# A change to a kernel

A Trainium2 kernel in Tile. Each change is traced through the code before it is run; then its result is given, and at the end why.

## The inputs

From the reference program:

~~~python
D_MODEL = 2048
BATCH = 1
SEQ = 512
DEPTH = 1
A_HEADS = 8
A_KV_HEADS = 2
A_HEAD_DIM = 128
IDX_HEADS = 16
IDX_DIM = 64
TOPK_MAX = 256
M_HEADS = 8
M_Q_LORA = 512
M_KV_LORA = 256
M_NOPE = 128
M_ROPE = 64
M_V = 128
D_FF = 5632
CONV_W = 3
ROPE_THETA = 500000.0
ROT_FRACTION = 4
EPS = 1e-6
Q_BLOCK = 128
N_ADA = 6
IN_SIZES = (A_HEADS * A_HEAD_DIM, A_KV_HEADS * A_HEAD_DIM, A_KV_HEADS * A_HEAD_DIM,
            IDX_HEADS * IDX_DIM, IDX_DIM, IDX_HEADS,
            M_Q_LORA, M_KV_LORA, M_ROPE,
            D_MODEL, D_MODEL)
IN_DIM = sum(IN_SIZES)
IDX_W_SCALE = (IDX_HEADS * IDX_DIM) ** -0.5
kernel_name = 'hybrid_dsa_mla_convffn_adaln'
_drawn_inputs = setup_inputs
def setup_inputs(seed: int = 0) -> dict:
    key = jax.random.key(seed)
    ks = jax.random.split(key, 24)
    f32 = jnp.float32
    def nrm(k, shape, scale):
        return jax.random.normal(k, shape, f32) * scale
    def gain(k, shape):
        return 1.0 + 0.02 * jax.random.normal(k, shape, f32)
    L, D = DEPTH, D_MODEL
    x = nrm(ks[0], (BATCH, SEQ, D), 1.0)
    c = nrm(ks[1], (BATCH, D), 1.0)
    offset = jax.random.randint(ks[2], (BATCH, 1), 0, 1024, dtype=jnp.int32)
    positions = (jnp.arange(SEQ, dtype=jnp.int32)[None, :] + offset).astype(jnp.int32)
    return {
        'x': x,
        'c': c,
        'positions': positions,
        'g_attn': gain(ks[3], (L, D)),
        'g_ffn': gain(ks[4], (L, D)),
        'w_ada': nrm(ks[5], (L, D, N_ADA * D), 0.5 * D ** -0.5),
        'b_ada': nrm(ks[6], (L, N_ADA * D), 0.01),
        'w_in': nrm(ks[7], (L, D, IN_DIM), D ** -0.5),
        'g_qa': gain(ks[8], (L, A_HEAD_DIM)),
        'g_ka': gain(ks[9], (L, A_HEAD_DIM)),
        'g_mq_lat': gain(ks[10], (L, M_Q_LORA)),
        'w_mq_up': nrm(ks[11], (L, M_Q_LORA, M_HEADS * (M_NOPE + M_ROPE)), M_Q_LORA ** -0.5),
        'g_mkv_lat': gain(ks[12], (L, M_KV_LORA)),
        'w_mkv_up': nrm(ks[13], (L, M_KV_LORA, M_HEADS * (M_NOPE + M_V)), M_KV_LORA ** -0.5),
        'g_qm': gain(ks[14], (L, M_NOPE + M_ROPE)),
        'g_km': gain(ks[15], (L, M_NOPE + M_ROPE)),
        'w_pa': nrm(ks[16], (L, A_HEADS * A_HEAD_DIM, D), (A_HEADS * A_HEAD_DIM) ** -0.5),
        'w_pb': nrm(ks[17], (L, M_HEADS * M_V, D), (M_HEADS * M_V) ** -0.5),
        'w_o': nrm(ks[18], (L, D, D), D ** -0.5),
        'w_up': nrm(ks[19], (L, D, 2 * D_FF), D ** -0.5),
        'w_conv': nrm(ks[20], (L, CONV_W, 2 * D_FF), CONV_W ** -0.5),
        'b_conv': nrm(ks[21], (L, 2 * D_FF), 0.01),
        'w_down': nrm(ks[22], (L, D_FF, D), D_FF ** -0.5),
    }
def setup_inputs(seed=0):
    import zlib
    import numpy as np
    out = dict(_drawn_inputs(seed))
    spreads = {}
    factors = {'g_attn': 8.0,
     'g_ffn': 8.0,
     'b_ada': 6.117,
     'g_qa': 8.0,
     'g_ka': 8.0,
     'g_mq_lat': 8.0,
     'w_mq_up': 2.819,
     'g_mkv_lat': 8.0,
     'g_qm': 8.0,
     'g_km': 8.0,
     'b_conv': 33.7}
    for name, (base, spread) in spreads.items():
        noise = np.random.default_rng([zlib.crc32(name.encode()), seed]).standard_normal(out[name].shape)
        drawn = base * np.exp(spread * noise) if base else spread * noise
        out[name] = jnp.asarray(drawn.astype(out[name].dtype))
    for name, factor in factors.items():
        out[name] = (out[name] * factor).astype(out[name].dtype)
    return out
~~~

## The kernel

This version passes the check below. Parts that the changes do not touch are left out, as marked.

~~~python
import math
from collections import deque
from contextlib import ExitStack, nullcontext
import concourse.bass as bass
import concourse.tile as tile
from concourse import mybir
from concourse.masks import make_identity
from concourse._compat import with_exitstack
F32 = mybir.dt.float32
F32R = mybir.dt.float32r
BF = mybir.dt.bfloat16
I32 = mybir.dt.int32
AF = mybir.ActivationFunctionType
ALU = mybir.AluOpType
AX = mybir.AxisListType
P = 128
T = 512
D = 2048
KD = D // P
EPS = 1e-6
NEG = -1e30
THETA = 500000.0
C_QA, C_KA, C_QI, C_KI = 0, 1024, 1536, 2560
C_MQ, C_MKV, C_GA, C_GB = 2640, 3152, 3472, 5520
DFF = 5632
@with_exitstack
def trunk_layer_kernel(
    ctx: ExitStack,
    tc: tile.TileContext,
    x, c, positions, g_attn, g_ffn, w_ada, b_ada, w_in, w_gs, g_qa, g_ka, g_mq_lat, w_mq_up,
    g_mkv_lat, w_mkv_up, g_qm, g_km, w_pa, w_pb, w_o, w_up, w_ups, w_conv, b_conv, w_downs,
    out,
    n_slots=81,
    PRI=4000,
    GP=3,
    U1=4,
    U2=10,
    PLAN="A0 A1|A2 A3|B0 B1 B2 B3|A4 A5 A6 A7|B4 B5 B6 B7|A8 A9 A10 A11|B8 B9 B10 B11|A12 A13 A14 A15 B12 B13 B14 B15",
    TS=0.36,
    TP=1.25,
    TB=1.25,
    TO=1.25,
    HG=2,
    AFT=(-1,),
    HPRI=400,
    PEU=((2, 5, 8, 11, 14),) + ((),) * 7,
    WU=(50, 20),
    DH=(5, 6, 6, 5),
    LATE=(36, 44),
    HOLD=21,
):
    nc = tc.nc
    V, A, G, PE, SP = nc.vector, nc.scalar, nc.gpsimd, nc.tensor, nc.sync
    pool = ctx.enter_context(tc.tile_pool(name="main", bufs=1))
    sm = ctx.enter_context(tc.tile_pool(name="small", bufs=6))
    psum = ctx.enter_context(tc.tile_pool(name="psum", bufs=1, space=bass.MemoryType.PSUM))
    dram = ctx.enter_context(tc.tile_pool(name="scratch", bufs=1, space=bass.MemoryType.DRAM))
    cur = [None] * n_slots
    free = deque(range(n_slots))
    held = {}
    clock = [0]
    rested = [0] * n_slots
    def get(dt=F32):
        i = min(free, key=lambda n: rested[n])
        free.remove(i)
        if cur[i] is None or cur[i].dtype != dt:
            cur[i] = pool.tile([P, T], dt, name=f"slot{i}", tag=f"slot{i}")
        held[id(cur[i])] = i
        return cur[i]
    def getr():
        return get(F32R)
    def put(*ts, lag=2):
        for t in ts:
            i = held.pop(id(t))
            rested[i] = clock[0] + lag
            free.append(i)
    bank = [psum.tile([P, T], F32, name=f"bank{i}") for i in range(8)]
    WR, WS = 5 * 1104, 6 * 1104
    wraw = pool.tile([P, WR], F32, name="raw")
    whl = pool.tile([P, WS], F32R, name="whl")
    hi_b, lo_b, rawq, raw_at = [], [], deque(), []
    cnt = {"wt": 0, "half": 0, "at": 0}
    def weight_bufs(nr, nh, w):
        assert nr * w <= WR and 2 * nh * w <= WS and len(rawq) == len(raw_at)
        age = [[i for i, t in enumerate(rawq) if t is b[0]][0] for b in raw_at]
        def freed(x):
            return max([a for a, (_, lo, hi) in zip(age, raw_at) if lo < x + w and x < hi], default=0)
        raw_at[:] = [(wraw[:, i * w:(i + 1) * w], i * w, (i + 1) * w) for i in sorted(range(nr), key=lambda i: freed(i * w))]
        rawq.clear()
        rawq.extend(b[0] for b in raw_at)
        hi_b[:] = [whl[:, 2 * i * w:(2 * i + 1) * w] for i in range(nh)]
        lo_b[:] = [whl[:, (2 * i + 1) * w:(2 * i + 2) * w] for i in range(nh)]
        cnt["wt"] = 0
    weight_bufs(5, 3, 1104)
    def r32(ap):
        return ap.bitcast(F32)
    def wtile(src, k0, kg, c0, n, pri=PRI, more=None, behind=None):
        i = cnt["wt"] % len(hi_b)
        cnt["wt"] += 1
        raw = rawq.popleft()
        w = kg * n
        if more:
            w += more[1]
        hi, lo = hi_b[i][:, :w], lo_b[i][:, :w]
        with tc.high_priority(offset=pri):
            SP.dma_start(raw[:, :kg * n].rearrange("p (k n) -> p k n", k=kg),
                         src[k0 * P:(k0 + kg) * P, c0:c0 + n].rearrange("(k p) n -> p k n", p=P))
            if more:
                SP.dma_start(raw[:, n:w], src[k0 * P:(k0 + 1) * P, more[0]:more[0] + more[1]])
            with tc.issue_after(behind.ins) if behind else nullcontext():
                A.activation(hi, raw[:, :w], AF.Copy)
                V.tensor_tensor(lo, raw[:, :w], r32(hi), ALU.subtract)
        rawq.append(raw)
        if more:
            return hi, lo
        return (hi.rearrange("p (k n) -> p k n", k=kg), lo.rearrange("p (k n) -> p k n", k=kg))
    def split(dst_hi, dst_lo, src):
        A.activation(dst_hi, src, AF.Copy)
        V.tensor_tensor(dst_lo, src, r32(dst_hi), ALU.subtract)
    def mm3(o, lh, ll, rh, rl, first, last):
        PE.matmul(o, lh, rh, start=first, stop=False)
        PE.matmul(o, lh, rl, start=False, stop=False)
        PE.matmul(o, ll, rh, start=False, stop=last)
    def lin_fm(*a, tick=None, **k):
        for _ in lin_steps(*a, **k):
            if tick:
                tick()
    def lin_steps(src, c0, act, K, banks, evac, M=4):
        kn = 8 // M
        for kg in range(0, K, kn):
            wh, wl = wtile(src, kg, kn, c0, M * P)
            for m in range(M):
                ms = slice(m * P, (m + 1) * P)
                for i in range(kn):
                    k = kg + i
                    ah, al = act[k]
                    mm3(banks[m], wh[:, i, ms], wl[:, i, ms], ah, al, k == 0, k == K - 1)
                if kg + kn == K:
                    evac(m, banks[m])
            yield None
    def lin_tm(src, c0, n, act, K, banks, evac, k0=0, tick=None):
        for kg in range(0, K, 2):
            wh, wl = wtile(src, k0 + kg, 2, c0, n)
            for tb in range(4):
                ts = slice(tb * P, (tb + 1) * P)
                for i in range(2):
# ... lines 147 to 154 left out
    def half():
        cnt["half"] += 1
        return bank[4:8] if cnt["half"] % 2 == 0 else bank[0:4]
    ident = pool.tile([P, P], F32, name="ident")
    make_identity(nc, ident)
    ones = pool.tile([P, 1], F32, name="ones")
    V.memset(ones, 1.0)
    ones_r = pool.tile([P, P], F32R, name="ones_r")
    A.activation(ones_r, ones.to_broadcast([P, P]), AF.Copy)
    mhalf = pool.tile([P, 4], F32, name="mhalf")
    G.memset(mhalf, -0.5)
    def load_x():
        xs = [[get() for cs in range(4)] for tb in range(4)]
        for tb in range(4):
            for cs in range(4):
                SP.dma_start(xs[tb][cs], x[tb * P:(tb + 1) * P, cs * 512:(cs + 1) * 512])
        return xs
    def rows(ap):
        return ap.rearrange("o (j p) -> (o j) p", p=P)
# ... lines 174 to 189 left out
    def late_loads():
        SP.dma_start(posi, rows(positions))
        for j in range(3):
            SP.dma_start(v2[0:88, j * P:(j + 1) * P], rows(w_conv[j:j + 1, :]))
        SP.dma_start(v2[0:88, 3 * P:4 * P], rows(b_conv))
        SP.dma_start(grow[:, 0:32], g_qa[:, 0:32].to_broadcast([P, 32]))
        SP.dma_start(grow[:, 32:64], g_ka[:, 0:32].to_broadcast([P, 32]))
        SP.dma_start(grow[:, 64:128], g_qm[:, P:192].to_broadcast([P, 64]))
        SP.dma_start(grow[:, 128:192], g_km[:, P:192].to_broadcast([P, 64]))
    col1 = pool.tile([P, P], F32, name="col1")
    col2 = pool.tile([P, 26], F32, name="col2")
    c_act = pool.tile([P, KD], F32, name="c_act")
# ... lines 202 to 204 left out
    Z = zslot[:, 0:256].bitcast(BF)
    G.memset(Z, 0.0)
    G.affine_select(out=Z[:, 384:512], in_=Z[:, 384:512], compare_op=ALU.is_ge, fill=NEG,
                    base=0, pattern=[[-1, P]], channel_multiplier=1)
    def rsqrt_mean(dst, ss, n, w):
        v = sm.tile([P, w], F32, name="rsm")
        V.tensor_scalar(v, ss, 1.0 / n, EPS, op0=ALU.mult, op1=ALU.add)
        G.tensor_tensor(dst, v, mhalf[:, :w], ALU.pow)
    def keep_warm(n):
        for _ in range(n):
            PE.matmul(bank[6][:, 0:P], r32(ones_r), r32(ones_r), start=True, stop=True)
    keep_warm(WU[0])
    ssx = pool.tile([P, 16], F32, name="ssx")
    rstd = pool.tile([P, 4], F32, name="rstd")
    junk, junk2 = get(), get()
    for tb in range(4):
# ... lines 221 to 226 left out
        ssr = sm.tile([P, 1], F32, name="ss1")
        V.tensor_reduce(ssr, ssx[:, tb * 4:tb * 4 + 4], axis=AX.X, op=ALU.add)
        rsqrt_mean(rstd[:, tb:tb + 1], ssr, D, 1)
        for q in range(4):
            if tb > 1 and q % 2:
                A.activation(xs[tb][q], xs[tb][q], AF.Copy, scale=rstd[:, tb:tb + 1])
            else:
                V.tensor_scalar(xs[tb][q], xs[tb][q], rstd[:, tb:tb + 1], None, op0=ALU.mult)
    put(junk, junk2)
    def bcast_rows(cols, b):
        t = get()
        for tb in range(4):
            PE.matmul(b[:, tb * P:(tb + 1) * P], cols[:, tb:tb + 1].to_broadcast([P, P]), ident,
                      start=True, stop=True)
        V.tensor_copy(t, b)
        return t
# ... lines 243 to 249 left out
    for ks in (range(0, 7), range(7, 14), range(14, KD)):
# ... lines 251 to 254 left out
        for k in ks:
            t = get()
            A.activation(t, bank[k % 7], AF.Copy)
            xT.append(t)
    for r in xs:
        put(*r)
    mod = pool.tile([P, 96], F32, name="mod")
    s_a = pool.tile([P, KD], F32, name="s_a")
    s_f = pool.tile([P, KD], F32, name="s_f")
    def mod_cols(dst, ps, bcol):
        V.tensor_tensor(dst, ps, bcol, ALU.add)
# ... lines 266 to 271 left out
    def ada_units(g, ks):
        acc = accs[g % 2]
        for k in ks:
# ... lines 275 to 279 left out
            if on_pe:
                for q in range(4):
                    PE.matmul(bank[7][:, g * 4 + q:g * 4 + q + 1], raw[:, q * P:(q + 1) * P],
                              c_act[:, k:k + 1], start=g == 0 and k == PEU[0][0] and q == 0,
                              stop=False, skip_group_check=True)
            else:
                with tc.issue_after(cols0[g - 1].ins) if g in (1, 2) else nullcontext():
                    if k == 0:
                        V.tensor_scalar(acc, raw, c_act[:, k:k + 1], None, op0=ALU.mult)
# ... lines 289 to 292 left out
    def ada_sum(g):
        for q in range(4):
            PE.matmul(bank[7][:, g * 4 + q:g * 4 + q + 1], accs[g % 2][:, q * P:(q + 1) * P], ones,
                      start=False, stop=q == 3, skip_group_check=True)
    def ada_cols(g):
        mb = bank[7][:, g * 4:g * 4 + 4]
        mod_cols(mod[:, 2 * g:2 * g + 2], mb[:, 0:2], col1[:, 2 * g:2 * g + 2])
        mod_cols(mod[:, 16 + 2 * g:18 + 2 * g], mb[:, 2:4], col1[:, 16 + 2 * g:18 + 2 * g])
        cols0.append(V.scalar_tensor_tensor(s_a[:, 2 * g:2 * g + 2], mod[:, 16 + 2 * g:18 + 2 * g], 1.0,
                                            col1[:, 96 + 2 * g:98 + 2 * g], op0=ALU.add, op1=ALU.mult))
    part = {"A": [None] * 7, "B": [None] * 7}
    def quarter_k(j, w):
        name, k = items[j]
        wh, wl = w
        hh, hl = h[k]
        first = j == 0 or items[j - 1][0] != name
        last = j + 1 == len(items) or items[j + 1][0] != name
        if first:
            seg0[0] = k
        seg = seg0[0]
        def fin(i, b, r=P):
            if last:
                if not seg:
                    part[name][i] = get()
                t = part[name][i][0:r]
                if seg:
                    V.tensor_tensor(t, t, b, ALU.add)
                elif i % 2:
                    V.tensor_copy(t, b)
                else:
                    A.activation(t, b, AF.Copy)
# ... lines 324 to 346 left out
    seg0 = [0]
    def prefetch(i, behind=None):
        if i < len(items) and i not in ws:
            name, k = items[i]
            if name == "A":
                hi, lo = wtile(w_in, k, 1, C_QI, 1104, pri=0, behind=behind)
                ws[i] = hi[:, 0], lo[:, 0]
            else:
                ws[i] = wtile(w_in, k, 1, C_KA, 512, pri=0, more=(C_GA, 384))
    def mod_tiles(g):
        with tc.high_priority(offset=HPRI) if g < 2 else nullcontext():
            ada_cols(g)
            for k in (2 * g, 2 * g + 1):
                hi, lo, t = getr(), getr(), ht[k % 2]
                A.activation(t, xT[k], AF.Identity, bias=mod[:, k:k + 1], scale=s_a[:, k:k + 1])
                A.activation(hi, t, AF.Copy)
                last_h[0] = V.tensor_tensor(lo, t, r32(hi), ALU.subtract)
                h.append((hi, lo))
                put(xT[k])
# ... lines 366 to 401 left out
    wcv = pool.tile([P, 4, 88], F32, name="wcv")
# ... lines 403 to 409 left out
    pos_c = pool.tile([P, 4], F32, name="pos_c")
    V.tensor_copy(pos_c, bank[7][:, 256:260])
    NF = 56
# ... lines 413 to 423 left out
    MAGIC = 12582912.0
    TWO_PI = 2.0 * math.pi
# ... lines 426 to 428 left out
    V.tensor_scalar(nn, nn, MAGIC, None, op0=ALU.add)
# ... lines 430 to 432 left out
    PIC = 3.1415925
# ... lines 434 to 464 left out
    def rope(t3, H, rot, name, tb):
        h = rot // 2
        tmp = sm.tile([P, 2, H, rot], F32, name="ropetmp", bufs=2)
        a, b = tmp[:, 0], tmp[:, 1]
        cr = tabs[name][:, tb, 0, :]
        sr = tabs[name][:, tb, 1, :]
        V.tensor_tensor(a, t3[:, :, 0:rot], cr[:, None, :].to_broadcast([P, H, rot]), ALU.mult)
        V.tensor_tensor(b[:, :, 0:h], t3[:, :, h:rot], sr[:, None, 0:h].to_broadcast([P, H, h]), ALU.mult)
        V.tensor_tensor(b[:, :, h:rot], t3[:, :, 0:h], sr[:, None, h:rot].to_broadcast([P, H, h]), ALU.mult)
        V.tensor_tensor(t3[:, :, 0:rot], a, b, ALU.add)
    AT = bank[4:8]
    MM = bank[0:4]
    def at_bank():
        cnt["at"] += 1
        return AT[cnt["at"] % 4]
# ... lines 480 to 482 left out
    wi = pool.tile([P, 4, 16], F32, name="wi")
# ... lines 484 to 502 left out
    for tb in range(1, 4):
        S = (tb + 1) * P
# ... lines 505 to 532 left out
        m8 = sm.tile([P, 8], F32, name="m8")
        wk = rl[0]
        src = acc
# ... lines 536 to 542 left out
        cgt = sm.tile([P, 1], F32, name="cgt")
        V.tensor_scalar(gt, acc[:, :S], thr, None, op0=ALU.is_gt)
        V.tensor_reduce(cgt, gt, axis=AX.X, op=ALU.add)
# ... lines 546 to 549 left out
        V.scalar_tensor_tensor(pre, pre, cgt, eq, op0=ALU.is_le, op1=ALU.mult)
# ... lines 551 to 558 left out
    def head_ss(dst, src3, i):
        n, d = src3.shape[1], src3.shape[2]
        t = sq[i % 2][:, :n * d].rearrange("p (n d) -> p n d", n=n)
        A.activation(t, src3, AF.Square)
        V.tensor_reduce(dst, t, axis=AX.X, op=ALU.add)
    nsc_a = pool.tile([P, 4, 8], F32, name="nsc_a")
# ... lines 565 to 567 left out
    for tb in range(4):
        t = kva[tb]
        k3 = t[:, 0:256].rearrange("p (n d) -> p n d", n=2)
        ss = sm.tile([P, 2], F32, name="ss2")
        head_ss(ss, k3, tb)
        r = sm.tile([P, 2], F32, name="rs2")
# ... lines 574 to 580 left out
        A.activation(kaT[g], b, AF.Copy, scale=gk_col)
    def ev_qa(cb):
        def ev(tb, b):
# ... lines 584 to 586 left out
            ss = sm.tile([P, 4], F32, name="ss4")
            head_ss(ss, q3, tb)
            n = nsc_a[:, tb, cb * 4:cb * 4 + 4]
            r = sm.tile([P, 4], F32, name="rs4")
# ... lines 591 to 604 left out
    def attend_bufs():
        att["p"] = [get() for _ in range(5)]
        att["t"] = [get() for _ in range(5)]
        att["o"] = [getr() for _ in range(4)]
    def attend_free(kinds="pto"):
        for k in kinds:
            put(*att[k])
    def quad(bufs, i):
        a, b = bufs[2 * i], bufs[2 * i + 1]
        return {3: a, 2: b[:, 128:512], 1: bufs[4][:, i * 256:(i + 1) * 256], 0: b[:, 0:128]}
    hcount = [0]
    def attend(*a):
        attend_pv(*attend_p(*a))
    def attend_p(qk, maskf, nsc, vf, dh, dl):
# ... lines 619 to 621 left out
        for qb in (3, 2, 1, 0):
            S = (qb + 1) * P
# ... lines 624 to 626 left out
            mn = sm.tile([P, 1], F32, name="mn")
            su = sm.tile([P, 1], F32, name="su")
            ri = sm.tile([P, 1], F32, name="ri")
# ... lines 630 to 654 left out
    oa_d = [(dram.tile([P, T], F32R, name=f"oah{i}"), dram.tile([P, T], F32R, name=f"oal{i}")) for i in range(8)]
    ob_d = [(dram.tile([P, T], F32R, name=f"obh{i}"), dram.tile([P, T], F32R, name=f"obl{i}")) for i in range(6)]
# ... lines 657 to 661 left out
    def ada_stream():
        for n, cb in enumerate(ada_blocks):
            assert len(pend) < 3
            acc = ada_acc[n % 3]
            for kp in range(8):
                if ada_in_slots[0]:
                    ts = [ada_ring.popleft(), ada_ring.popleft()] if ada_ring else [get(), get()]
                    for i in range(2):
                        k = kp * 2 + i
                        SP.dma_start(ts[i], w_ada[k * P:(k + 1) * P, cb * 512:(cb + 1) * 512])
                else:
                    raw = rawq.popleft()
                    t = raw[:, 0:1024].rearrange("p (k n) -> p k n", k=2)
                    SP.dma_start(t, w_ada[kp * 2 * P:(kp + 1) * 2 * P, cb * 512:(cb + 1) * 512]
# ... lines 676 to 684 left out
                if ada_ring_on[0]:
                    ada_ring.extend(ts)
                elif ada_in_slots[0]:
                    put(*ts)
                else:
                    rawq.append(raw)
                yield None
            pend.append((cb, acc))
            done[0] += 1
    pend = []
# ... lines 695 to 698 left out
    def ticker(rate, fb=None):
        def tick():
            credit[0] += rate
            while credit[0] >= 1.0:
                credit[0] -= 1.0
                next(stream, None)
                age[0] = age[0] + 1 if pend else 0
                if fb and age[0] > 3:
                    flush_cols(fb())
        return tick
    gtr_d = {cb: dram.tile([P, T], F32, name=f"gtr{cb}") for cb in (8, 9, 10, 11)}
    def flush_cols(b):
        while pend:
            cb, acc = pend.pop(0)
            hi, lo = getr(), getr()
            split(hi, lo, acc)
            PE.matmul(b, ones_r, hi, start=True, stop=False)
            PE.matmul(b, ones_r, lo, start=False, stop=True)
            put(hi, lo)
            if cb in gtr_d:
                A.activation(acc, b, AF.Copy)
                G.dma_start(gtr_d[cb], acc)
            else:
# ... lines 722 to 724 left out
                s4 = sm.tile([P, 4], F32, name="ss4")
                V.tensor_reduce(s4, a3, axis=AX.X, op=ALU.add)
                mod_cols(mod[:, cb * 4:cb * 4 + 4], s4, col1[:, cb * 4:cb * 4 + 4])
    def gate_row(t, cb):
        G.dma_start(t, gtr_d[cb])
        G.dma_start(t, b_ada[0:1, cb * 512:(cb + 1) * 512].to_broadcast([P, T]), accum_op=ALU.add)
    def reload(d):
        pairs = []
        for dh, dl in d:
            th, tl = getr(), getr()
            G.dma_start(th, dh)
            G.dma_start(tl, dl)
            pairs.append((th, tl))
        return pairs
    last = {}
    gate_d = [dram.tile([P, T], F32, name=f"gate{k}") for k in range(2 * KD)]
# ... lines 741 to 743 left out
    def ev_store(dst, j0):
        def ev(m, b):
            t = gst[m % 2]
            if m % 2:
                V.tensor_copy(t, b)
            else:
                A.activation(t, b, AF.Copy)
            last["store"] = G.dma_start(dst[j0 + m], t)
        return ev
    krot = pool.tile([P, 4, 64], F32, name="krot")
    ss_kr = pool.tile([P, 4], F32, name="ss_kr")
    kvT = [(getr(), getr()) for _ in range(2)]
    gmq, gmkv = col2[:, 16:20], col2[:, 20:22]
    def lat_rows(t, n, i):
        ss = sm.tile([P, 1], F32, name="ss1")
        A.activation(sq[i % 2][:, :n], t[:, :n], AF.Square, accum_out=ss)
        r = sm.tile([P, 1], F32, name="rs1")
        rsqrt_mean(r, ss, n, 1)
        V.tensor_scalar(t[:, :n], t[:, :n], r, None, op0=ALU.mult)
    def lat_T(ts, dst, gcol, k0=0):
        for k, (hi, lo) in enumerate(dst, k0):
            b = at_bank()
            for tb in range(4):
                PE.transpose(b[:, tb * P:(tb + 1) * P], ts[tb][:, k * P:(k + 1) * P], ident)
            A.activation(hi, b, AF.Copy, scale=gcol[:, k:k + 1])
            V.scalar_tensor_tensor(lo, b, gcol[:, k:k + 1], r32(hi), op0=ALU.mult, op1=ALU.subtract)
    ml = [get() for _ in range(4)]
    def ev_mkv(tb, b):
        t = ml[tb]
        A.activation(t[:, :320], b, AF.Copy)
        lat_rows(t, 256, tb)
        A.activation(sq[tb % 2][:, 0:64], t[:, 256:320], AF.Square, accum_out=ss_kr[:, tb:tb + 1])
        V.tensor_copy(krot[:, tb], t[:, 256:320])
        rope(krot[:, tb:tb + 1, :], 1, 64, "km", tb)
# ... lines 778 to 781 left out
    def ev_mq(tb, b):
        A.activation(ml2[tb], b, AF.Copy)
        lat_rows(ml2[tb], 512, tb)
    lin_tm(w_in, C_MQ, 512, h, KD, MM, ev_mq)
    mq_d = [(dram.tile([P, T], F32R, name=f"mqh{i}"), dram.tile([P, T], F32R, name=f"mql{i}")) for i in range(4)]
    for k, (dh, dl) in enumerate(mq_d):
        hi, lo = getr(), getr()
# ... lines 789 to 793 left out
    def gate_steps():
        for n in list(range(GP)) + [7]:
            j0 = 3 + n * 4
            yield from lin_steps(w_in, C_GA + j0 * P, h, KD, MM, ev_store(gate_d, j0), M=1 if n == 7 else 4)
    gates = gate_steps()
    tick = ticker(1, at_bank)
    def fill(n, ticks=0):
        for _ in range(n):
            if next(gates, 0) == 0:
                break
            for _ in range(ticks):
                tick()
    attend_bufs()
    ada_in_slots[0] = True
    prev = None
    for hd in range(9):
        if hd < 8:
            g = hd // 4
            def qk(o, qb, S, hd=hd, g=g):
                PE.matmul(o[:, :S], qaT[qb, g][:, (hd % 4) * P:(hd % 4 + 1) * P], kaT[g][:, :S], start=True, stop=True)
            state = attend_p(qk, lambda qb: mask[qb], lambda qb, hd=hd: nsc_a[:, qb, hd:hd + 1],
                             lambda kc, g=g: kva[kc][:, 256 + g * P:256 + (g + 1) * P], *oa_d[hd])
        fill(1, 1)
        if prev:
# ... lines 818 to 827 left out
    HT = T // 2
    KH = KD // 2
    WN = KH * P
    def sums(ts, n):
        return [tuple(x[:, (k % 2) * HT:(k % 2 + 1) * HT] for x in ts[n][k // 2]) for k in range(KH)]
    def quarter(act, k0, c0):
        return [(act[k0 + k][0][:, c0:c0 + HT], act[k0 + k][1][:, c0:c0 + HT]) for k in range(KH)]
    def operands(act, ts):
        return (quarter(act, 0, 0), quarter(act, KH, 0), quarter(act, KH, HT)) + tuple(sums(ts, n) for n in range(4))
    def sum_tiles(raw, ts):
        for n in range(4):
            hi, lo = getr(), getr()
            split(hi, lo, raw[n])
            ts[n].append((hi, lo))
            put(raw[n])
    class Pair:
        def __init__(self, rs, load, fin, K=KH, scale=None):
            self.rs, self.load, self.fin, self.K, self.scale = rs, load, fin, K, scale
    def seven(work, pairs_of_banks, hook=None, AHEAD=2, ring=None):
        def pair_steps(n, p):
            bx, by = pairs_of_banks[n % len(pairs_of_banks)]
            X, Y, Z = bx[:, :HT], by[:, :HT], by[:, HT:]
            L, E = {}, {}
            W = p.K * P
            g1, g2 = p.scale or (None, None)
            r11, r21, r22, t1, t2, t3, t4 = p.rs
            def done(t):
                rawq.append(t)
            def load(blk):
                t = rawq.popleft()
                SP.dma_start(t[:, :W], p.load(blk))
                return t
            def hilo(t):
                i = cnt["wt"] % len(hi_b)
                cnt["wt"] += 1
                hi, lo = hi_b[i][:, :W], lo_b[i][:, :W]
                split(hi, lo, t[:, :W])
                return hi, lo
            def comb(o, a, b, op):
                V.tensor_tensor(o[:, :W], a[:, :W], b[:, :W], op)
            def copy(o, b, g):
                if g is not None:
                    A.activation(o, b, AF.Copy, scale=g)
                else:
                    A.activation(o, b, AF.Copy)
            def plus(o, b, g):
                if g is not None:
                    V.scalar_tensor_tensor(o, b, g, o, op0=ALU.mult, op1=ALU.add)
                else:
                    V.tensor_tensor(o, b, o, ALU.add)
            def p1():
                L[11] = load(0)
                L[21] = load(1)
                return hilo(L[11])
            def p7():
                s3 = rawq.pop()
                comb(s3, L[21], L[11], ALU.subtract)
                r = hilo(s3)
                done(s3)
                L[22] = load(3)
                return r
            def p6():
                comb(L[21], L[21], L[22], ALU.add)
                comb(L[11], L[21], L[11], ALU.subtract)
                r = hilo(L[11])
                L[12] = load(2)
                return r
            def p2():
                return hilo(L[12])
            def p5():
                r = hilo(L[21])
                comb(L[12], L[12], L[11], ALU.subtract)
                done(L[11])
                done(L[21])
                return r
            def p4():
                r = hilo(L[22])
                done(L[22])
                return r
            def p3():
                r = hilo(L[12])
                done(L[12])
                return r
            def e1():
                E["u1"] = ring.popleft() if ring else get()
                copy(E["u1"][:, :HT], X, g1)
            def e7():
                E["u2"] = ring.popleft() if ring else get()
                copy(E["u2"][:, HT:], Y, g2)
            def e6():
                copy(E["u2"][:, :HT], X, g2)
            def e2():
                plus(E["u1"][:, :HT], Z, g1)
            def e5():
                plus(E["u2"][:, HT:], X, g2)
            def e4():
                plus(E["u2"][:, :HT], Y, g2)
            def e3():
                copy(E["u1"][:, HT:], X, g1)
                p.fin(E["u1"], E["u2"])
            return ((p1, X, r11, e1, True), (p7, Y, t3, e7, True), (p6, X, t2, e6, False), (p2, Z, r21, e2, False),
                    (p5, X, t1, e5, False), (p4, Y, t4, e4, False), (p3, X, r22, e3, False))
        steps = [st + (p.K,) for n, p in enumerate(work) for st in pair_steps(n, p)]
        ready = {}
        def prepare(q):
            if q < len(steps):
                ready[q] = steps[q][0]()
        def start(*qs):
            for q in qs or range(AHEAD):
                prepare(q)
        def run(then=None):
            for q, (_, o, r, ev, first, K) in enumerate(steps):
                prepare(q + AHEAD)
                if then:
                    then(q - len(steps))
                wh, wl = ready.pop(q)
                assert len(r) == K
                for k in range(K):
                    ks = slice(k * P, (k + 1) * P)
                    rh, rl = r[k]
                    last = k == K - 1
                    PE.matmul(o, wh[:, ks], rh, start=first and k == 0, stop=False, skip_group_check=True)
                    PE.matmul(o, wh[:, ks], rl, start=False, stop=False, skip_group_check=True)
                    PE.matmul(o, wl[:, ks], rh, start=False, stop=last, skip_group_check=True)
                ev()
                clock[0] += 1
                if hook:
                    hook(q, len(steps))
        return start, run
    put(*gst)
    put(*sq)
    h_sums = [[], [], [], []]
    for i in range(KH // 2):
        raw = [get() for _ in range(4)]
        ta, tb_ = get(), get()
        for j in range(2):
            k, o = 2 * i + j, slice(j * HT, (j + 1) * HT)
            for t, (hi, lo) in ((ta, h[k]), (tb_, h[k + KH])):
                V.tensor_tensor(t, r32(hi), r32(lo), ALU.add)
            V.tensor_tensor(raw[0][:, o], ta[:, HT:], ta[:, :HT], ALU.subtract)
            V.tensor_tensor(raw[1][:, o], tb_[:, HT:], raw[0][:, o], ALU.subtract)
            V.tensor_tensor(raw[2][:, o], ta[:, :HT], raw[1][:, o], ALU.subtract)
            V.tensor_tensor(raw[3][:, o], tb_[:, :HT], raw[1][:, o], ALU.subtract)
        put(ta, tb_)
        sum_tiles(raw, h_sums)
    G0 = 3 + 4 * GP
    def gate_out(i):
        def fin(u1, u2):
            G.dma_start(gate_d[G0 + 2 * i], u1)
            G.dma_start(gate_d[G0 + 2 * i + 1], u2)
            put(u1, u2)
        return fin
    mqT = []
    def reload_mq():
        for t in h[:KH]:
            put(*t)
        mqT.extend(reload(mq_d))
    gate_tick = ticker(TS, at_bank)
    def gate_hook(q, n):
        gate_tick()
        if q == n - 7:
            reload_mq()
    rs = operands(h, h_sums)
    start, run = seven([Pair(rs, lambda blk, i=i: w_gs[i, blk], gate_out(i)) for i in range((31 - G0) // 2)],
          ((MM[0], MM[1]), (MM[2], MM[3])), gate_hook)
    start()
# ... lines 994 to 999 left out
    def up_pair(hp):
# ... lines 1001 to 1004 left out
        def two(ts, tb):
            o = (tb % 2) * 256
            return ts[tb // 2][:, o:o + 256].rearrange("p (n d) -> p n d", n=2)
        def ev_up(tb, b, kn=kn, vv=vv, kr3=kr3, two=two):
            b4 = b.rearrange("p (n e d) -> p n e d", n=2, e=2)
            k3 = two(kn, tb)
            A.activation(k3, b4[:, :, 0, :], AF.Copy)
            V.tensor_copy(two(vv, tb), b4[:, :, 1, :])
            ss = sm.tile([P, 2], F32, name="ss2")
            head_ss(ss, k3, tb)
            V.tensor_scalar(ss, ss, ss_kr[:, tb:tb + 1], None, op0=ALU.add)
            r = sm.tile([P, 2], F32, name="rs2")
# ... lines 1017 to 1025 left out
        for a in range(2):
            b = at_bank()
            for tb in range(4):
                PE.transpose(b[:, tb * P:(tb + 1) * P], two(kn, tb)[:, a, :], ident)
            A.activation(kT[a], b, AF.Copy, scale=gkm_col)
        b = at_bank()
        for tb in range(4):
            PE.transpose(b[:, tb * P:(tb + 1) * P], kr[:, tb * P:(tb + 1) * P], ident)
        for a in range(2):
            A.activation(kTr[a][a * 64:(a + 1) * 64], b[a * 64:(a + 1) * 64], AF.Copy)
        put(*kn)
        put(kr)
# ... lines 1038 to 1040 left out
        nsc_b = sm.tile([P, 4, 2], F32, name="nsc_b", bufs=3)
        def ev_qup(tb, b, qn=qn, qr3=qr3, nsc_b=nsc_b, two=two):
            b3 = b.rearrange("p (n d) -> p n d", n=2)
            q3 = two(qn, tb)
            A.activation(q3, b3[:, :, 0:P], AF.Copy)
            V.tensor_copy(qr3[:, tb], b3[:, :, P:192])
            ss = sm.tile([P, 2], F32, name="ss2")
# ... lines 1048 to 1051 left out
            r = sm.tile([P, 2], F32, name="rs2")
# ... lines 1053 to 1070 left out
    def attend_pair(hp):
        qT, qTr, kT, kTr, vv, nsc_b, two = pairs.pop(hp)
        for a in range(2):
            def qk(o, qb, S, a=a, qT=qT, qTr=qTr, kT=kT, kTr=kTr):
                qs = slice(qb * P, (qb + 1) * P)
                PE.matmul(o[:, :S], qTr[:, qs], kTr[a][:, :S], start=True, stop=False)
                PE.matmul(o[:, :S], qT[a][:, qs], kT[a][:, :S], start=False, stop=True)
            attend(qk, lambda qb: Z[:, 384 - qb * P:512], lambda qb, a=a, n=nsc_b: n[:, qb, a:a + 1],
                   lambda kc, a=a, vv=vv, two=two: two(vv, kc)[:, a, :], *(ob_d[hp * 2 + a] if hp < 3 else (None, None)))
        put(*vv)
        put(*kT)
        put(*qT)
        put(*kTr, qTr)
    pa_d = [dram.tile([P, T], F32, name=f"pa{k}") for k in range(KD)]
    def pa_block(cb):
        flush_cols(MM[3])
        lin_fm(w_pa, cb * 512, oa, 8, MM, ev_store(pa_d, cb * 4), tick=ticker(TP))
# ... lines 1088 to 1097 left out
    attend_free("pt")
    ada_in_slots[0] = ada_ring_on[0] = True
    ada_ring.extend(get() for _ in range(6))
    for t in oa:
        put(*t)
# ... lines 1103 to 1109 left out
    def load_gates(cb):
        ts = []
        for m in range(4):
            j = cb * 4 + m
            a, g, b = get(), get(), get()
            with tc.issue_after(last["store"].ins) if cb else nullcontext():
                G.dma_start(a, pa_d[j])
                G.dma_start(g, gate_d[j])
                G.dma_start(b, gate_d[KD + j])
            with tc.issue_after(last["exp"].ins):
                A.activation(g, g, AF.Sigmoid)
                A.activation(b, b, AF.Sigmoid)
            V.tensor_tensor(a, a, g, ALU.mult)
            put(g)
            ts.append((a, b))
        return ts
    def ev_pb(ts):
        def ev(m, b):
            a, g = ts[m]
            V.tensor_tensor(g, g, b, ALU.mult)
            V.tensor_tensor(a, a, g, ALU.add)
            hi, lo = getr(), getr()
            split(hi, lo, a)
            put(a, g)
            mg.append((hi, lo))
        return ev
    for cb in range(4):
# ... lines 1137 to 1141 left out
    ss1 = pool.tile([P, 16], F32, name="ss1x")
    x1_d = [dram.tile([P, T], F32, name=f"x1_{k}") for k in range(KD)]
# ... lines 1144 to 1147 left out
    def ev_o(db):
# ... lines 1149 to 1151 left out
        for tb in range(4):
            G.dma_start(xs[tb], x[tb * P:(tb + 1) * P, db * 512:(db + 1) * 512])
        x1.append(xs)
        def ev(tb, b):
            t = tmp_o[tb % 2]
            V.tensor_tensor(t, b, g, ALU.mult)
            V.tensor_tensor(xs[tb], xs[tb], t, ALU.add)
            A.activation(sqt, xs[tb], AF.Square, accum_out=ss1[:, tb * 4 + db:tb * 4 + db + 1])
            if tb == 3:
                put(g)
        return ev
    def x1_T(db, bk):
        for m in range(4):
            for tb in range(4):
                PE.transpose(bk[m][:, tb * P:(tb + 1) * P], x1[db][tb][:, m * P:(m + 1) * P], ident)
            t = get()
            A.activation(t, bk[m], AF.Copy)
            G.dma_start(x1_d[db * 4 + m], t)
            x1T.append(t)
        put(*x1[db])
    for db in range(4):
# ... lines 1173 to 1183 left out
    ssr2 = sm.tile([P, 4], F32, name="ss4")
    V.tensor_reduce(ssr2, ss1.rearrange("p (t q) -> p t q", t=4), axis=AX.X, op=ALU.add)
    rstd2 = pool.tile([P, 4], F32, name="rstd2")
# ... lines 1187 to 1195 left out
    for k in range(KD):
        t = x1T[k]
        hi, lo = getr(), getr()
        with tc.issue_after(lo_i[k - HG].ins) if k >= HG else nullcontext():
            V.scalar_tensor_tensor(t, t, s_f[:, k:k + 1], rbc2, op0=ALU.mult, op1=ALU.mult)
        A.activation(hi, t, AF.Identity, bias=mod[:, 48 + k:49 + k])
        lo_i.append(V.scalar_tensor_tensor(lo, t, mod[:, 48 + k:49 + k], r32(hi), op0=ALU.add, op1=ALU.subtract))
        h2.append((hi, lo))
    put(rbc2)
    def conv(j, b):
        t = get()
        A.activation(t, b, AF.Identity, bias=wcv[:, 3, j:j + 1], scale=wcv[:, 2, j:j + 1])
        V.scalar_tensor_tensor(t[:, 1:], b[:, :T - 1], wcv[:, 1, j:j + 1], t[:, 1:], op0=ALU.mult, op1=ALU.add)
        V.scalar_tensor_tensor(t[:, 2:], b[:, :T - 2], wcv[:, 0, j:j + 1], t[:, 2:], op0=ALU.mult, op1=ALU.add)
        return t
    NF_ = DFF // P
    NG = DFF // 512
    KINDS = ("r11", "t3", "t2", "r21", "t1", "t4", "r22")
    KEPT = {"r11": (0, 0), "r21": (1, 0), "r22": (1, 1), "t1": (2, 0), "t2": (2, 1), "t3": (3, 0), "t4": (3, 1)}
    f_d = [[dram.tile([P, T if n else HT], F32, name=f"f{n}_{i}") for n in range(4)] for i in range(NF_ // 2)]
    first_of = []
    def f_out(j, b):
        i = j // 2
        if j % 2 == 0:
            first_of.append(b)
            G.dma_start(f_d[i][0], b[:, :HT])
            return
        a = first_of.pop()
        p, q = get(), get()
        V.tensor_tensor(p[:, :HT], a[:, HT:], a[:, :HT], ALU.subtract)
        V.tensor_tensor(p[:, HT:], b[:, HT:], p[:, :HT], ALU.subtract)
        V.tensor_tensor(q[:, :HT], a[:, HT:], b[:, HT:], ALU.subtract)
        V.tensor_tensor(q[:, HT:], b[:, :HT], p[:, HT:], ALU.subtract)
        for n, t in ((1, b), (2, p), (3, q)):
            G.dma_start(f_d[i][n], t)
        put(a, b, p, q, lag=4)
    tsum = [[], [], [], []]
    def sum_step(i):
        raw = [get() for _ in range(4)]
        for j in range(2):
            k, o = 2 * i + j, slice(j * HT, (j + 1) * HT)
            ta, tb_ = x1T[k], x1T[k + KH]
            b1, b2 = mod[:, 48 + k:49 + k], mod[:, 48 + k + KH:49 + k + KH]
            V.tensor_tensor(raw[0][:, o], ta[:, HT:], ta[:, :HT], ALU.subtract)
            V.scalar_tensor_tensor(raw[1][:, o], tb_[:, HT:], b2, raw[0][:, o], op0=ALU.add, op1=ALU.subtract)
            V.scalar_tensor_tensor(raw[2][:, o], ta[:, :HT], b1, raw[1][:, o], op0=ALU.add, op1=ALU.subtract)
            V.scalar_tensor_tensor(raw[3][:, o], tb_[:, :HT], b2, raw[1][:, o], op0=ALU.add, op1=ALU.subtract)
            put(ta, tb_)
        sum_tiles(raw, tsum)
    steps_done = [0]
    def sum_tick():
        steps_done[0] += 1
        if steps_done[0] in (2, 4, 6, 10):
            sum_step(len(tsum[0]))
    def up_group(grp):
        gt = []
        def ev_g(m, b):
            t = conv(grp * 4 + m, b)
            A.activation(t, t, AF.Silu)
            gt.append(t)
        bk = half()
        flush_cols(bk[3])
        lin_fm(w_up, grp * 512, h2, KD, bk, ev_g, tick=sum_tick)
        def ev_v(m, b):
            t = conv(44 + grp * 4 + m, b)
            V.tensor_tensor(t, t, gt[m], ALU.mult)
            f_out(grp * 4 + m, t)
            put(gt[m])
        lin_fm(w_up, 512 + grp * 512, h2, KD, half(), ev_v, tick=sum_tick)
    put(*ada_acc)
    up_group(0)
    late = deque()
    def f_tile(i, u1, u2, give):
        j = 4 + i
        g = conv(j, u1)
        A.activation(g, g, AF.Silu)
        v = conv(44 + j, u2)
        give((u1, u2))
        V.tensor_tensor(v, v, g, ALU.mult)
        f_out(j, v)
        put(g)
    def ffn_out(i):
        def fin(u1, u2):
            if i < NF_ - 4 - len(LATE):
                f_tile(i, u1, u2, ring.extend)
            else:
                late.append((i, u1, u2))
                ring.extend((get(), get()))
        return fin
    base = [sum(DH[:c]) for c in range(len(DH))]
    ops = [{n: [] for n in KINDS} for _ in DH]
    held_by = [{n: [] for n in KINDS} for _ in DH]
    halves = [[(n, i) for n in KINDS for i in range(DH[c])] for c in range(len(DH))]
    tiles = deque((c, hs[i:i + 2]) for c, hs in enumerate(halves) for i in range(0, len(hs), 2))
    coming = deque()
    def load_tile():
        c, hs = tiles.popleft()
        t = get()
        for e, (n, i) in enumerate(hs):
            m, o = KEPT[n]
            G.dma_start(t[:, e * HT:(e + 1) * HT], f_d[base[c] + i][m][:, o * HT:(o + 1) * HT])
        coming.append((c, hs, t, clock[0]))
    def split_tile():
        c, hs, t, _ = coming.popleft()
        w = len(hs) * HT
        hi, lo = getr(), getr()
        split(hi[:, :w], lo[:, :w], t[:, :w])
        put(t, lag=1)
        held_by[c][hs[-1][0]] += [hi, lo]
        for e, (n, _) in enumerate(hs):
            o = slice(e * HT, (e + 1) * HT)
            ops[c][n].append((hi[:, o], lo[:, o]))
    def rests(k):
        return sum(rested[i] <= clock[0] for i in free) >= k
    def ahead(step, last):
        first = [sum(56 for _ in DH[:c]) for c in range(len(DH))]
        def due(c, n):
            return first[c] + KINDS.index(n) - step
        for now in (False, True):
            if coming and coming[0][0] <= last:
                c, hs, _, at = coming[0]
                n = hs[0][0]
                if due(c, n) <= 2 or not (now or c and step < HOLD) and clock[0] >= at + 4 and rests(4) and len(free) >= 2 + KEEP \
                        and (due(c, n) < 12 or step % 2 == 0):
                    split_tile()
        for _ in range(2):
            if tiles and tiles[0][0] <= last:
                c, hs = tiles[0]
                n = hs[0][0]
                if due(c, n) <= 5 or len(coming) < (9 if due(c, n) < 24 else 4) and rests(3) and len(free) > KEEP:
                    load_tile()
    KEEP = 5
    def up_hook(q, n):
        last = q - (n - 7)
        if last == 0:
            for t in h2[:KH]:
                put(*t)
        elif last in (1, 2, 4, 5):
            for t in tsum[{1: 2, 2: 1, 4: 0, 5: 3}[last]]:
                put(*t)
        elif last == 6:
            for t in h2[KH:]:
                put(*t)
        if q >= n - 56:
            ahead(q - n, 0)
    all_banks = [(bank[2 * i], bank[2 * i + 1]) for i in range(4)]
    rs = operands(h2, tsum)
    work_up = [Pair(rs, lambda blk, i=i: w_ups[i, blk], ffn_out(i)) for i in range(NF_ - 4)]
    def down_pair(c, j):
        ns = (2 * j, 2 * j + 1)
        x1 = []
        def load(blk):
            if c == len(DH) - 1 and not x1:
                for n in ns:
                    x1.append(get())
                    G.dma_start(x1[-1], x1_d[n])
            return w_downs[c][j, blk]
        def fin(*us):
            for i, (n, u) in enumerate(zip(ns, us)):
                if x1:
                    V.tensor_tensor(u, u, x1[i], ALU.add)
                    (SP if j == KD // 2 - 1 else G).dma_start(out[n * P:(n + 1) * P, :], u)
                else:
                    G.dma_start(x1_d[n], u, accum_op=ALU.add)
            ring.extend(us)
            put(*x1)
        o = ops[c]
        return Pair(tuple(o[n] for n in ("r11", "r21", "r22", "t1", "t2", "t3", "t4")), load, fin, K=DH[c],
                    scale=tuple(mod[:, 80 + n:81 + n] for n in ns))
    ring = deque(get() for _ in range(4))
    up_start, up_run = seven(work_up, all_banks, up_hook, ring=ring)
    work = [down_pair(c, j) for c in range(len(DH)) for j in range(KD // 2)]
    def hook(q, n):
        c, r = divmod(q, 56)
        if r >= 49:
            put(*held_by[c][KINDS[r - 49]])
        ahead(q + 1, c + 1)
        if q in LATE:
            f_tile(*late.popleft(), lambda us: put(*us))
    down_start, down_run = seven(work, all_banks, hook, AHEAD=3, ring=ring)
    def turn(q):
        if q == -2:
            assert cnt["wt"] % 3 == 0
            weight_bufs(7, 4, 768)
        if q >= -2:
            down_start(q + 2)
    cnt["wt"] = 3 - len(work_up) * 7 % 3
    up_start()
    up_run(turn)
    down_start(2)
    down_run()
_INS = ['x', 'c', 'positions', 'g_attn', 'g_ffn', 'w_ada', 'b_ada', 'w_in', 'g_qa', 'g_ka', 'g_mq_lat',
        'w_mq_up', 'g_mkv_lat', 'w_mkv_up', 'g_qm', 'g_km', 'w_pa', 'w_pb', 'w_o', 'w_up', 'w_conv',
        'b_conv', 'w_down']
_FLAT = {'x', 'w_ada', 'w_in', 'w_mq_up', 'w_mkv_up', 'w_pa', 'w_pb', 'w_o', 'w_up', 'w_conv', 'w_down'}
def kernel(**inputs):
    import numpy as _np
    import concourse.bacc as _bacc
    from concourse.bass_utils import run_bass_kernel_spmd as _run
    nc = _bacc.Bacc("TRN2", target_bir_lowering=False, num_devices=1, dynamic_dma_scratch_size=4096)
    arrays, args = {}, []
    def given(name, a):
        a = _np.ascontiguousarray(a)
        arrays[f"in_{name}"] = a
        args.append(nc.dram_tensor(f"in_{name}", a.shape, mybir.dt.from_np(a.dtype), kind="ExternalInput").ap())
    def pack(a, cols):
        b = _np.stack([_np.stack([a[:, c:c + P] for c in pair]) for pair in cols])
        n = a.shape[0] // (2 * P)
        b = b.reshape(len(cols), 2, 2, n, P, P).transpose(0, 2, 1, 4, 3, 5)
        return b.reshape(len(cols), 4, P, n * P)
    for name in _INS:
        a = _np.asarray(inputs[name])
# ... lines 1408 to 1413 left out
        elif name == "w_down":
            dn, k0, ds = a.reshape(DFF // (2 * P), 2, P, D), 0, []
            for n in (5, 6, 6, 5):
                b = dn[k0:k0 + n].transpose(1, 0, 2, 3).reshape(2 * n * P, D)
                given(f"w_down{k0}", pack(b, [(j * P, (j + 1) * P) for j in range(0, KD, 2)]))
                ds.append(args.pop())
                k0 += n
            args.append(ds)
        elif name == "w_in":
            given(name, a)
# ... lines 1424 to 1426 left out
    args.append(nc.dram_tensor("out_0", (D, T), F32, kind="ExternalOutput").ap())
    with tile.TileContext(nc, schedule_with_timeline_sim=True) as tc:
        trunk_layer_kernel(tc, *args)
    r = _run(nc, [arrays], core_ids=[0])
    return r.results[0]["out_0"].T.reshape(1, T, D)
~~~

## The check

Each version is built for the chip and then run in the instruction-level simulator with its race detector on. The run must end, and the outputs must be finite and agree with the reference within bounds. A version can fail by a data race, a semaphore race, a deadlock, NaN or inf, wrong values, a read of memory that it has not written, or a refusal by the build. The simulator fills memory that was never written with NaN and refuses most reads of bytes that still belong to an earlier tile. Tile gives a tile its slot at its first write; tiles of one tag take their slots in the order in which the code first writes them, while other ready work may be reordered; a deadlock over slots is found when the kernel is built.

## Change 1, to the kernel above

~~~diff
--- before.py
+++ after.py
@@ -46,8 +46,8 @@
     PEU=((2, 5, 8, 11, 14),) + ((),) * 7,
     WU=(50, 20),
     DH=(5, 6, 6, 5),
-    LATE=(36, 44),
-    HOLD=21,
+    LATE=(84, 130),
+    HOLD=(-99, 21, 56, 112),
 ):
     nc = tc.nc
     V, A, G, PE, SP = nc.vector, nc.scalar, nc.gpsimd, nc.tensor, nc.sync
@@ -115,8 +115,15 @@
             return hi, lo
         return (hi.rearrange("p (k n) -> p k n", k=kg), lo.rearrange("p (k n) -> p k n", k=kg))
     def split(dst_hi, dst_lo, src):
-        A.activation(dst_hi, src, AF.Copy)
-        V.tensor_tensor(dst_lo, src, r32(dst_hi), ALU.subtract)
+        return (A.activation(dst_hi, src, AF.Copy),
+                V.tensor_tensor(dst_lo, src, r32(dst_hi), ALU.subtract))
+    mark = []
+    def behind(on):
+        st = ExitStack()
+        if on:
+            for i in mark:
+                st.enter_context(tc.issue_after(i.ins))
+        return st
     def mm3(o, lh, ll, rh, rl, first, last):
         PE.matmul(o, lh, rh, start=first, stop=False)
         PE.matmul(o, lh, rl, start=False, stop=False)
@@ -861,7 +868,7 @@
                 i = cnt["wt"] % len(hi_b)
                 cnt["wt"] += 1
                 hi, lo = hi_b[i][:, :W], lo_b[i][:, :W]
-                split(hi, lo, t[:, :W])
+                mark[:] = split(hi, lo, t[:, :W])
                 return hi, lo
             def comb(o, a, b, op):
                 V.tensor_tensor(o[:, :W], a[:, :W], b[:, :W], op)
@@ -1264,7 +1271,6 @@
         lin_fm(w_up, 512 + grp * 512, h2, KD, half(), ev_v, tick=sum_tick)
     put(*ada_acc)
     up_group(0)
-    late = deque()
     def f_tile(i, u1, u2, give):
         j = 4 + i
         g = conv(j, u1)
@@ -1274,14 +1280,27 @@
         V.tensor_tensor(v, v, g, ALU.mult)
         f_out(j, v)
         put(g)
+    late = [(NF_ - 4 - len(LATE) + n, [dram.tile([P, T], F32, name=f"late{n}{e}") for e in range(2)], [])
+            for n in range(len(LATE))]
     def ffn_out(i):
         def fin(u1, u2):
-            if i < NF_ - 4 - len(LATE):
-                f_tile(i, u1, u2, ring.extend)
-            else:
-                late.append((i, u1, u2))
-                ring.extend((get(), get()))
+            for n, ds, _ in late:
+                if n == i:
+                    G.dma_start(ds[0], u1)
+                    G.dma_start(ds[1], u2)
+                    ring.extend((u1, u2))
+                    return
+            f_tile(i, u1, u2, ring.extend)
         return fin
+    def late_tiles(q):
+        for at, (i, ds, us) in zip(LATE, late):
+            if q == at - 8:
+                for d in ds:
+                    us.append(get())
+                    G.dma_start(us[-1], d)
+            if q == at:
+                with behind(True):
+                    f_tile(i, *us, lambda ts: put(*ts))
     base = [sum(DH[:c]) for c in range(len(DH))]
     ops = [{n: [] for n in KINDS} for _ in DH]
     held_by = [{n: [] for n in KINDS} for _ in DH]
@@ -1299,7 +1318,8 @@
         c, hs, t, _ = coming.popleft()
         w = len(hs) * HT
         hi, lo = getr(), getr()
-        split(hi[:, :w], lo[:, :w], t[:, :w])
+        with behind(c > 0):
+            split(hi[:, :w], lo[:, :w], t[:, :w])
         put(t, lag=1)
         held_by[c][hs[-1][0]] += [hi, lo]
         for e, (n, _) in enumerate(hs):
@@ -1315,7 +1335,7 @@
             if coming and coming[0][0] <= last:
                 c, hs, _, at = coming[0]
                 n = hs[0][0]
-                if due(c, n) <= 2 or not (now or c and step < HOLD) and clock[0] >= at + 4 and rests(4) and len(free) >= 2 + KEEP \
+                if due(c, n) <= 2 or not now and step >= HOLD[c] and clock[0] >= at + 4 and rests(4) and len(free) >= 2 + KEEP \
                         and (due(c, n) < 12 or step % 2 == 0):
                     split_tile()
         for _ in range(2):
@@ -1370,8 +1390,7 @@
         if r >= 49:
             put(*held_by[c][KINDS[r - 49]])
         ahead(q + 1, c + 1)
-        if q in LATE:
-            f_tile(*late.popleft(), lambda us: put(*us))
+        late_tiles(q)
     down_start, down_run = seven(work, all_banks, hook, AHEAD=3, ring=ring)
     def turn(q):
         if q == -2:
~~~

### Trace

1. The diff, hunk by hunk.
 - `LATE` becomes (84, 130), and `HOLD` becomes a tuple indexed by chunk.
 - `split` returns its two instructions. `mark` and `behind(on)` are new and add same-engine ordering edges.
 - `hilo` stores its split in `mark`.
 - The `late` deque goes. A list replaces it, with two DRAM tiles `late{n}{e}` per entry. `ffn_out` stores u1 and u2 there, and `late_tiles(q)` reloads them at `at - 8` and runs `f_tile` at `at`.
 - `split_tile` runs under `behind(c > 0)`.
 - The non-forced split condition uses `HOLD[c]`.
 - The down hook calls `late_tiles(q)` after `ahead(q + 1, c + 1)`.

2. `split` return value and `mark`. Other callers ignore the tuple. `mark[:] = split(...)` keeps a ScalarE and a VectorE instruction, and `.ins` is read from builder results elsewhere (`cols0[g - 1].ins`, where a V result was stored). The name `behind` is also a parameter of `wtile` and `prefetch`; there it shadows the function locally and holds an instruction or None, as before. Nothing breaks.

3. Can the edges form a cycle? In `run`, `prepare(q + AHEAD)` with AHEAD=3 emits the `hilo` of step q+3 before the matmuls of q. It waits for its whl buffer, last read at step q-1 (four buffers after `weight_bufs(7, 4, 768)`). A split in hook q is ordered behind that. The forced split at `due(c, n) <= 2` with step=q+1 serves matmuls of step q+3 or later, which also need that `hilo`. All edges point backward in program order, so there is no cycle.

4. Numbering. NF_=44, so work_up has i = 0..39. `late` holds i = 38 and 39. In `f_tile`, j = 4+i, giving 42 and 43, both in `f_d[21]` (j//2 = 21). Step 84 runs j=42: `G.dma_start(f_d[i][0], b[:, :HT])`, and b stays in `first_of`. Step 130 runs j=43, which writes `f_d[21][1]`, `[2]` and `[3]`. The preceding j=41 is odd and pops its partner, so `first_of` pairs correctly.

5. The `late` DRAM tiles. They are written in `fin` of up pairs 38 and 39 and read at q = 76 and 122. The writer precedes the reader in program order, and Tile draws the semaphore. `ring.extend((u1, u2))` reuses the slots under tracked dependencies. Their last accesses before that reuse are the stores `G.dma_start(ds[0], u1)` and `G.dma_start(ds[1], u2)`.

6. Slots for the late tiles. Non-forced loads need `len(free) > KEEP` and non-forced splits need 7 free, so about five remain at q=76. Two are taken there, and two more for `g` and `v` at 84, before `give`. At 130 the extra p and q come after `give` has returned two. The supply holds.

7. Who reads `f_d[21]`, and when is that read emitted? DH=(5,6,6,5) gives base = 0, 5, 11, 17, so chunk 3 owns 17..21 and f_d[21] is its i=4. Halves of chunk 3 in order: index 0..4 is r11, 5..9 is t3, then t2, and so on. Two per tile: tile 0 = (r11,0),(r11,1); tile 2 = (r11,4),(t3,0); tile 4 = (t3,3),(t3,4). KEPT t3 = (3, 0), so tile 4 reads `f_d[21][3]`, whose only writer is emitted in the hook of q=130. Tile 2 reads `f_d[21][0]`, written at 84.

8. Can tile 4 be loaded before q=130? In the hook, last = c+1, so chunk 3 tiles are eligible from q=112 (c=2), with step=113. due(3, r11) = 168-113 = 55, so the load rule is `len(coming) < 4 and rests(3) and len(free) > KEEP`, twice per step. Four tiles alone fit in `coming`; tile 4 waits for one to be split.

9. When does chunk 3's first split occur? `HOLD[3]` = 112, so `step >= HOLD[c]` holds from 113. What remains: `clock[0] >= at + 4`, `rests(4)`, `len(free) >= 7` and an even step (due is at least 12). Chunk 2's leftovers must leave `coming` first. Its r22 is due at 118, so its last tiles are force-split from step 116, up to two a step, done by about 118. Chunk 3's tile 0 is loaded somewhere in 113..118 and can be split at an even step by about 122 to 124. In that same `ahead` call, `coming` drops to three and tile 4 is loaded.

10. Could a shortage of slots delay it past 130? Chunk 2 has 42 halves, so 21 tiles and 42 slots. Add 4 for the ring, 1 in `first_of`, 4 for `coming`, and 2 for the late reload at 122: 53 of 81, leaving 28 before chunk 3's own splits. Slots held by unseen lines are bounded: the up phase holds h2 (32), tsum (32), ring (4) and up to five `f_tile` temporaries, 73 in all, so at most 8 others can be held. About 20 stay free, well above 7. Chunk 1's slots were put at q = 105..111 (`r >= 49`), so they have rested by 114. No shortage.

11. Could the `now` loop or parity hold it back? `not now` admits one non-forced split per even step. From about 118 to 130 there are six or so even steps, and a single split is enough. Tile 4 is thus emitted several steps before the writer, and later tiles with t2's i=4 (half 14, tile 7) may follow suit.

12. Effect. `G.dma_start(t[:, ...], f_d[21][3][:, 0:HT])` is traced before any write to that DRAM tile. Tile derives dependencies from access history, so the later write cannot become this read's producer; it is at most ordered after it. In the old code the steps 36 and 44 lay in chunk 0, long before chunk 3 was eligible. The simulator's unwritten memory is NaN, and the read itself comes before NaN reaches a product.

13. Forecast: the fault to be met first is the load of never-written `f_d[21][3]` for chunk 3's t3 operand, emitted near step 120 while its writer sits at 130. It follows from the printed scheduling rules on every plausible slot count. NaN in the output would be its consequence, and a build refusal of a tile read without a write is a lesser alternative. The ordering edges and the late DRAM tiles appear sound.

Verdict before the run: it reads memory that it has not written, or goes out of bounds (chance of passing: 8 in 100).

### Result

The version produced NaN or inf.

~~~text
NonfiniteError: f3_21_10885 has 32768 nan elements, 100%
~~~

## Trying a fix

Steps 8 to 13 found this: f3_21 is f_d[21][3], and 32768 is 128 × 256, the half loaded for t3 with i = 4. Its writer is f_tile at 130. load_tile must wait for that store; gating it keeps both LATE values.

~~~diff
--- before.py
+++ after.py
@@ -1340,5 +1340,5 @@
                     split_tile()
         for _ in range(2):
-            if tiles and tiles[0][0] <= last:
+            if tiles and tiles[0][0] <= last and (step > LATE[-1] + 1 or all(base[tiles[0][0]] + i < NF_ // 2 - 1 for _, i in tiles[0][1])):
                 c, hs = tiles[0]
                 n = hs[0][0]
~~~

The hook of q=130 calls ahead with step 131 before f_tile, so 132 is the first step that may load from f_d[21]; all four parts are then stored. Chunk 3 stops after two tiles until then. About 36 steps remain before its first product at 168, enough for 18 tiles with the forced splits. Slots are used later, not in greater number. The remaining risk is a slot shortage near 161 or a hidden fault in the ordering edges. Chance of passing: 85 in 100.

The patched version passed the check.

The pass confirms that the tiles reading `f_d[21]` can wait until both late calls have stored it and still reach chunk 3 in time; it was not run on a chip. The patch cures the fault and keeps `LATE` and `HOLD`. It holds a little more than needed: tiles 2 and 3 of chunk 3 read only halves written by q=84, yet also wait for step 132, which gives up their early loading.

## Why change 1 failed

Tile takes dependencies from the order in which the code accesses a tile, so a write traced later can only be ordered after the read and cannot feed it. `load_tile` must therefore be called after the last `f_out` that fills its source. Before the change, `LATE=(36, 44)` put both calls ahead of q=112, where chunk 3 becomes eligible.

On a chip (not run) the load would take whatever DRAM held, and wrong sums would follow; the code settles that harm.

The trace in hindsight. The forecast named the right read and tile; the check reported it as NaN or inf, which the trace had given only as a consequence of that read. Steps 7 and 8 decided it: the read of the t3 half, and loads that become eligible 18 steps before the writer. Step 3 turns one bound round: `due(c, n) <= 2` with step=q+1 means that the tile's first half serves step q+3 or earlier, not "or later"; its conclusion that no cycle forms rests on program order and stands. Steps 9 and 10 estimated the split times and the free slots ("by about 122 to 124", "About 20 stay free"), partly over left-out lines; the result settles that slots did not delay the load past q=130, but not the exact step. The soundness of the `behind` edges and the late DRAM tiles is supported by the patched version, which keeps both.

To carry over. When a change delays the producer of a DRAM tile in a software-scheduled loop, compare the step that emits its last write with the earliest step at which the prefetch rule can emit a read of it, non-forced branch included; Tile will not put a later write ahead of an earlier read.
